# A change to a kernel

A Trainium2 kernel in raw Bass. Each change is traced through the code before it is run; then its result is given, and at the end why.

## The inputs

From the reference program:

~~~python
D_MODEL = 1024
BATCH = 1
SEQ = 512
DEPTH = 1
DEC_BATCH = 8
DEC_SEQ = 4
PAST_LEN = 2048
PAGE_SIZE = 128
DN_HEADS = 8
DN_HEAD_DIM = 128
DN_WIDTH = DN_HEADS * DN_HEAD_DIM
CONV_W = 4
DN_CONV_CH = 3 * DN_WIDTH
DN_CHUNK = 64
NSA_HEADS = 16
NSA_KV_HEADS = 2
NSA_GROUP = NSA_HEADS // NSA_KV_HEADS
NSA_HEAD_DIM = 64
NSA_WIDTH = NSA_HEADS * NSA_HEAD_DIM
NSA_KV_WIDTH = NSA_KV_HEADS * NSA_HEAD_DIM
CMP_BLOCK = 32
CMP_STRIDE = 16
CMP_RATIO = CMP_BLOCK // CMP_STRIDE
SLC_BLOCK = 64
N_SELECT = 16
WINDOW = 512
Q_BLOCK = 64
N_EXPERTS = 64
TOP_K = 6
N_GROUPS = 8
TOPK_GROUPS = 4
D_EXPERT = 256
D_SHARED = 256
ROUTED_SCALE = 2.5
MOE_BLOCK = 128
D_IN_PROJ = 4 * DN_WIDTH + 2 * DN_HEADS + NSA_WIDTH + 6 * NSA_KV_WIDTH + 3 * NSA_HEADS + 2 * D_MODEL
DEEPNORM_ALPHA = (2.0 * DEPTH) ** 0.25
DEEPNORM_BETA = (8.0 * DEPTH) ** -0.25
LN_EPS = 1e-5
RMS_EPS = 1e-6
NEG = -1e30
FORCE_BONUS = 1e6
F32 = jnp.float32
kernel_name = 'hybrid_gdn_nsa_moe_deepnorm_step'
~~~

The reference program's inputs, by name, type and shape:

~~~text
x_prompt: float32 [1, 512, 1024]
x_sample: float32 [8, 4, 1024]
cache_cmp_kv: float32 [1, 160, 128, 2, 2, 64]
cache_slc_kv: float32 [1, 160, 128, 2, 2, 64]
cache_win_kv: float32 [1, 8, 512, 2, 2, 64]
state_delta_S: float32 [1, 8, 8, 128, 128]
state_delta_conv: float32 [1, 8, 3, 3072]
page_table: int32 [8, 16]
w_in: float32 [1, 1024, 8000]
dn_conv_w: float32 [1, 4, 3072]
dn_A_log: float32 [1, 8]
dn_dt_bias: float32 [1, 8]
dn_norm_w: float32 [1, 128]
nsa_cmp_w1: float32 [1, 2, 2048, 64]
nsa_cmp_pos: float32 [1, 2, 32, 64]
nsa_cmp_w2: float32 [1, 2, 64, 64]
w_out: float32 [1, 1024, 1024]
ln1_g: float32 [1, 1024]
ln1_b: float32 [1, 1024]
w_router: float32 [1, 1024, 64]
b_router: float32 [1, 64]
w_exp_gate: float32 [1, 64, 1024, 256]
w_exp_up: float32 [1, 64, 1024, 256]
w_exp_down: float32 [1, 64, 256, 1024]
w_sh_gate: float32 [1, 1024, 256]
w_sh_up: float32 [1, 1024, 256]
w_sh_down: float32 [1, 256, 1024]
ln2_g: float32 [1, 1024]
ln2_b: float32 [1, 1024]
~~~

## The kernel

This version passes the check below. Parts that the changes do not touch are left out, as marked.

~~~python
from contextlib import ExitStack
import numpy as np
import concourse.bass as bass
from concourse import mybir
D = 1024
NP_TOK = 512
NB, NT = 8, 4
NS_TOK = NB * NT
NTOK = NP_TOK + NS_TOK
PAST, PAGE, NPOOL = 2048, 128, 160
NPG = PAST // PAGE
H, DH = 8, 128
CH = 3 * H * DH
QH, KVH, G, HD = 16, 2, 8, 64
WIN = 512
NE, DE = 64, 256
ALPHA = 2.0 ** 0.25
NEG = -1e30
P = 128
KD = D // P
NTILE = 5
# ... lines 22 to 27 left out
NCMP_P = 31
NCMP_S = 127
NBLK = 33
TOP_K = 6
ROUTED_SCALE = 2.5
ARENA = 38720
FIXED = 3
WIDE = [0, 1, 2] + [7 + 5 * n for n in range(11)]
FAR = 8192
RING = 6
GRING = 20
# ... lines 39 to 124 left out
def build(nc, io):
# ... lines 126 to 128 left out
    AX = mybir.AxisListType
    ctx = ExitStack()
    with ctx:
        def sb(name, shape, dt=fp32):
            return ctx.enter_context(nc.sbuf_tensor(name, shape, dt))
        def sem(name):
            taken.append(nc.alloc_semaphore(name=f"{name}_{stage[0]}"))
            return taken[-1]
# ... lines 137 to 154 left out
        hT = sb("hT", [P, KD, NTOK])
        kvt = sb("kvt", [P, NTILE, KVW])
        ident = sb("ident", [P, P])
# ... lines 158 to 166 left out
        arena = sb("arena", [P, ARENA])
        psum = ctx.enter_context(nc.psum_tensor("bank", [P, 8 * 512], fp32))
        banks = [psum[:, i * 512:(i + 1) * 512] for i in range(8)]
# ... lines 170 to 182 left out
        b.at = ARENA - RING * D
        wh = [b(KD, P) for _ in range(RING)]
        b.at = 0
# ... lines 186 to 196 left out
        rn = b(2, NTOK)
        gb = b(2, NTILE, P)
        kbT = b(NTOK)
        eg = b(NTOK)
        qgT = b(NTOK)
# ... lines 202 to 218 left out
        oT = b(NTOK)
        sgz = b(2, NTOK)
        cg = b(3, 27)
        assert b.at <= ARENA - RING * D, b.at
        q = Carve()
        qA = q(QH, NP_TOK)
        mgB = q(8, NTOK)
# ... lines 226 to 232 left out
        low = q.at
        q.at = low
# ... lines 235 to 244 left out
        assert q.at <= ARENA - RING * D
# ... lines 246 to 249 left out
        assert q.at <= tail
        q.at = tail
# ... lines 252 to 256 left out
        assert q.at <= ARENA, q.at
        q.at = low
# ... lines 259 to 269 left out
        at = q.at
        PTp.append(q(2, 5 * 512))
        assert q.at <= few, (q.at, few)
        q.at = at
        cmp_bias = q(4, QH, NCMP_P)
        sc_c = q(2, QH, 32)
        assert q.at <= at + 5 * 1024
        bf16 = mybir.dt.bfloat16
        flat = [v.rearrange("p k n -> p (k n)") for v in (xT, qA)]
        q.at = low
# ... lines 280 to 285 left out
        assert q.at <= few, (q.at, few)
        q.at = few
# ... lines 288 to 294 left out
        assert q.at <= tail, (q.at, tail)
        q.at = tail
# ... lines 297 to 299 left out
        assert q.at <= ARENA, q.at
        pages_at = lambda v: v.rearrange("p (g c) -> p g c", c=512)
        early = arena[:, 8192 + 8 * NTOK + NTILE * QH * 3:][:, 0:4 * 512]
# ... lines 303 to 311 left out
        spare.at = 0
        spare_flat = kvt.rearrange("p t c -> p (t c)")
        def sp_(*shape):
            n = width(shape)
            ap = spare_flat[:, spare.at:spare.at + n]
            spare.at += n
            assert spare.at <= 4 * KVW, spare.at
# ... lines 319 to 357 left out
        d.at = KD * NTOK
        x1 = d(NTILE, D)
        lnw = d(4, D)
# ... lines 361 to 363 left out
        slots, slots_half, room, far = lists[:, 0:P], lists[:, P:2 * P], lists[:, 2 * P:2 * P + NE], lists[:, 2 * P + NE:]
        bnst = d(2, 6)
        lnst = d(4)
        keep_d = d.at
        wout = [v[:, 0:KD // 2 * D].rearrange("p (k n) -> p k n", n=D) for v in flat]
        wr = d(KD, NE)
        brow = d(NE)
        tokens = d(NTILE, 3)
        before8 = d(G, G)
        routing = d(2 * NE + 2)
        rt = [d(NTILE, NE) for _ in range(6)]
# ... lines 375 to 380 stand in the diff
        shd = d(2, D)
        shs = [d(DE) for _ in range(3)]
        loads_end = d.at
        d.at = keep_d + 4000
        d.at = loads_end - 2048 - 3 * DE - 4096
# ... lines 386 to 390 left out
        key = d(NE)
        perm = d(NE)
        ranks = d(2)
# ... lines 394 to 415 stand in the diff
        y_rows = nc.dram_tensor("y_rows", (NTOK * TOP_K, D), fp32).ap()
        tk = {n: sb(n, [P, NTILE, H]) for n in ("beta", "gg", "gcum", "bg", "kd", "glast", "hbeta", "tmpa", "tmpb", "tmpc")}
        hb = sb("hb", [P, 2, H])
        page_ids = sb("page_ids", [1, NB * NPG], mybir.dt.int32)
        page_all = sb("page_all", [P, NB * NPG], mybir.dt.int32)
        pair_ids = sb("pair_ids", [P, NGRP], mybir.dt.int32)
# ... lines 422 to 430 left out
        def tok(t):
            return (t * P, P if t < 4 else NS_TOK)
# ... lines 433 to 440 left out
        xt_banked = sem("xt_banked")
# ... lines 442 to 502 left out
        h_ready = sem("h_ready")
# ... lines 504 to 508 left out
        def _(sp):
            for t, (name, dst) in enumerate((("ident", ident[:, :]), ("tri", tri[:, :]), ("tri_s", tri_s[:, :]),
# ... lines 511 to 515 left out
            w = io["w_in"][0].rearrange("(k p) n -> p k n", p=P)
# ... lines 517 to 540 left out
            blocks = [COL_QKV, COL_QKV + D, COL_QKV + 2 * D, COL_Z, COL_MG]
# ... lines 542 to 576 left out
        def _(pe):
            mm, tr = nc.tensor.matmul, nc.tensor.transpose
            pe.wait_ge(consts_in, 16 * 7)
            pe.wait_ge(x_in, 32)
            for t in range(NTILE):
                _, n = tok(t)
                for half in range(2):
# ... lines 584 to 586 left out
                    for k in range(4):
                        last = tr(banks[i % 2][:, k * P:k * P + n], xrow[0:n, t, (4 * half + k) * P:(4 * half + k + 1) * P],
                                  ident[0:n, 0:n])
                    last.then_inc(xt_banked, 1)
            pe.wait_ge(xt_ready, 2 * NTILE)
            pe.wait_ge(wkv_in, 32)
            for t in range(NTILE):
                t0, n = tok(t)
# ... lines 595 to 610 left out
            tr(banks[5][:, 0:96], y[0:96, 0, 0:P], ident[0:96, 0:96]).then_inc(cw_banked, 1)
# ... lines 612 to 637 left out
            def delta(h):
# ... lines 639 to 675 left out
                tr(b6[0:32, P:2 * P], act[:, 2, S0:], ident[:, :]).then_inc(tok_banked, 1)
# ... lines 677 to 692 left out
                tr(b6[0:32, 0:32], U[0:32, 4, 0:32], ident[0:32, 0:32]).then_inc(t_banked, 1)
# ... lines 694 to 761 left out
        def _(sc):
            actv = nc.scalar.activation
            step = Steps(sc, act_step)
            for t in range(NTILE):
                t0, n = tok(t)
                for half in range(2):
                    i = 2 * t + half
                    sc.wait_ge(xt_banked, i + 1)
# ... lines 770 to 825 left out
            def delta(h):
# ... lines 827 to 834 left out
                if h >= 1:
                    sc.wait_ge(h_ready, h)
# ... lines 837 to 1185 left out
        def _(pe):
            mm, tr = nc.tensor.matmul, nc.tensor.transpose
# ... lines 1188 to 1401 left out
            def acc_turned(job):
                pe.wait_ge(od_saved, job + 1)
                bank = turn_bank()
                tr(bank[0:HD, 0:P], acc[:, SAMPLE_JOBS[job][0]], ident[:, :]).then_inc(tr_banked, 1)
            def kept_turned(job):
# ... lines 1407 to 1409 left out
                tr(bank[0:32, 0:P], kept[:, pair % 2, 0:32], ident[:, :]).then_inc(tr_banked, 1)
# ... lines 1411 to 1720 left out
        def _(pool):
# ... lines 1722 to 1727 left out
            for g in range(NGRP):
# ... lines 1729 to 1731 left out
                nc.gpsimd.indirect_dma_start(out=ring[:, g % GRING], out_offset=None, in_=pair_pool,
                                             in_offset=bass.IndirectOffsetOnAxis(ap=pair_ids[:, g:g + 1], axis=0),
                                             bounds_check=NPOOL * 64 - 1, oob_is_err=False).then_inc(page_in[g % GRING], 16)
            slc_pool = io["cache_slc_kv"][0].rearrange("n (j b) s h d -> (n j) (b s h d)", b=2)
            def page_pair(seq, g):
                nc.gpsimd.indirect_dma_start(out=seq_rows[seq][g], out_offset=None, in_=slc_pool,
                                             in_offset=bass.IndirectOffsetOnAxis(ap=pair_ids[:, seq * 8 + g:seq * 8 + g + 1], axis=0),
                                             bounds_check=NPOOL * 64 - 1, oob_is_err=False).then_inc(slc_in[seq], 16)
# ... lines 1740 to 1769 left out
        def _(dve):
# ... lines 1771 to 1826 left out
            wide = lambda v: v.rearrange("p (h o) -> p h o", o=1).to_broadcast([P, QH, NCMP_P])
            def cmp_max(t):
# ... lines 1829 to 1835 left out
                step(V.tensor_tensor(live, live, wide(cst[t % 2]), ALU.subtract), cs_max)
            def cmp_share(t):
                live, c = sc_c[:, t % 2, :, 0:NCMP_P], cst[t % 2]
                dve.wait_ge(cs_exp, t + 1)
                step(V.tensor_reduce(c, live, AX.X, ALU.add))
                step(V.reciprocal(c, c))
                step(V.scalar_tensor_tensor(c, c, cmp_any[:, t:t + 1], g4[:, t, :, 0], ALU.mult, ALU.mult))
                step(V.tensor_tensor(live, live, wide(c), ALU.mult), cs_ready)
# ... lines 1844 to 1892 left out
            def merge(p):
                dve.wait_ge(vals_banked, p + 1)
                step(V.tensor_tensor(mgB[:, p, 0:NP_TOK], banks[6], mgB[:, p, 0:NP_TOK], ALU.mult), acc_used)
                V.tensor_tensor(hT[:, p, 0:NP_TOK], hT[:, p, 0:NP_TOK], mgB[:, p, 0:NP_TOK], ALU.add)
# ... lines 1897 to 1932 left out
            def job_max(job):
# ... lines 1934 to 1952 left out
                V.tensor_reduce(neg_s[:, b:b + 1], low_s[:, b, 0:nc_ + 1], AX.X, ALU.min).then_inc(sd_max, 1)
# ... lines 1954 to 1985 left out
            step(V.tensor_reduce(gate, g3.rearrange("p a (h b) -> p a b h", b=3), AX.X, ALU.add))
# ... lines 1987 to 2002 left out
            step(V.tensor_tensor(hT[:, :, NP_TOK:], hT[:, :, NP_TOK:], mgB[:, :, NP_TOK:], ALU.add), of_ready)
# ... lines 2004 to 2010 left out
        sh_in = sem("sh_in")
        o_banked = sem("o_banked")
        res_ready = sem("res_ready")
# ... lines 2014 to 2019 stand in the diff
        lg_banked = sem("lg_banked")
        sc_exp = sem("sc_exp")
        lg_saved = sem("lg_saved")
        mask_ready = sem("mask_ready")
# ... lines 2024 to 2030 left out
        first_in = sem("first_in")
# ... lines 2032 to 2041 left out
        def _(sp):
            sp.dma_start(x1[:, 0:4, :], io["x_prompt"][0].rearrange("(t p) d -> p t d", p=P)).then_inc(d_in, 16)
            sp.dma_start(x1[0:NS_TOK, 4, :], io["x_sample"].rearrange("b t d -> (b t) d")).then_inc(d_in, 16)
            for n, name in enumerate(("ln1_g", "ln1_b", "ln2_g", "ln2_b")):
                sp.dma_start(lnw[:, n], io[name].to_broadcast([P, D])).then_inc(d_in, 16)
            sp.dma_start(wr, io["w_router"][0].rearrange("(k p) n -> p k n", p=P)).then_inc(r_in, 16)
            sp.dma_start(brow, io["b_router"].to_broadcast([P, NE])).then_inc(r_in, 16)
            sp.dma_start(before8, io["before8"].rearrange("p (a b) -> p a b", a=G)).then_inc(r_in, 16)
            sp.dma_start(tokens, io["tokens"].rearrange("p (t c) -> p t c", c=3)).then_inc(r_in, 16)
            sp.dma_start(routing, io["routing"]).then_inc(r_in, 16)
            sp.dma_start(lists, io["lists"]).then_inc(r_in, 16)
            sp.dma_start(shgu[:, :, 0:DE], io["w_sh_gate"][0].rearrange("(k p) n -> p k n", p=P)).then_inc(sh_in, 16)
            sp.dma_start(shgu[:, :, DE:], io["w_sh_up"][0].rearrange("(k p) n -> p k n", p=P)).then_inc(sh_in, 16)
# ... lines 2055 to 2068 stand in the diff
            sp.wait_ge(first_in, 16 * 9)
        @block.tensor
        def _(pe):
            mm, tr = nc.tensor.matmul, nc.tensor.transpose
            for t in range(NTILE):
                t0, n = tok(t)
                if t >= 2:
                    pe.wait_ge(res_ready, 2 * (t - 1))
                for half in range(2):
                    for k in range(KD):
                        last = mm(banks[2 * (t % 2) + half][0:n, :], hT[:, k, t0:t0 + n], wout[k // 4][:, k % 4, half * 512:half * 512 + 512],
                                  start=(k == 0), stop=(k == KD - 1))
                last.then_inc(o_banked, 1)
            for t in range(NTILE):
                t0, n = tok(t)
                pe.wait_ge(x1_ready, t + 1)
                for half in range(2):
# ... lines 2086 to 2088 left out
                    for k in range(4):
                        last = tr(banks[4 + i % 2][:, k * P:k * P + n], x1[0:n, t, (4 * half + k) * P:(4 * half + k + 1) * P], ident[0:n, 0:n])
# ... lines 2091 to 2093 left out
            for t in range(NTILE):
                t0, n = tok(t)
                for k in range(KD):
                    last = mm(banks[6][0:n, t * NE:(t + 1) * NE], xT[:, k, t0:t0 + n], wr[:, k], start=(k == 0), stop=(k == KD - 1))
            last.then_inc(lg_banked, 1)
            pe.wait_ge(sh_in, 48)
            for t in range(NTILE):
                t0, n = tok(t)
                if t >= 1:
                    pe.wait_ge(s_h_ready, t)
                for k in range(KD):
                    last = mm(banks[0][0:n, :], xT[:, k, t0:t0 + n], shgu[:, k], start=(k == 0), stop=(k == KD - 1))
                last.then_inc(s_gu_banked, 1)
                pe.wait_ge(s_h_ready, t + 1)
                for f in range(2):
                    last = tr(banks[1][:, f * P:f * P + n], shs[1][0:n, f * P:f * P + P], ident[0:n, 0:n])
# ... lines 2110 to 2126 left out
            for t in range(NTILE):
                last = tr(banks[4 + t // 4][:, t % 4 * P:t % 4 * P + P], maskg[:, t].rearrange("p a e -> p (a e)"), ident[:, :])
# ... lines 2129 to 2141 left out
                last = mm(banks[7][:, 320:384], ones[:, :], mask[:, u], start=(u == 0), stop=(u == 4))
            last.then_inc(pos_banked, 1)
        @block.scalar
# ... lines 2145 to 2155 stand in the diff
                    i = 2 * t + half
                    sc.wait_ge(x1t_banked, i + 1)
                    actv(xT[:, 4 * half:4 * half + 4, t0:t0 + n], banks[4 + i % 2][:, :].rearrange("p (k n) -> p k n", k=4)[:, :, 0:n],
# ... lines 2159 to 2161 left out
            for t in range(NTILE):
                n = tok(t)[1]
                sc.wait_ge(s_gu_banked, t + 1)
                actv(shs[0][0:n], banks[0][0:n, 0:DE], ACT.Silu).then_inc(s_sg_ready, 1)
# ... lines 2166 to 2172 left out
        def _(dve):
# ... lines 2174 to 2176 left out
            def norm(t, i, gain, done):
                n = tok(t)[1]
                for half in range(2):
                    step(V.bn_stats(bnst[0:n, half], x1[0:n, t, half * 512:half * 512 + 512]))
                step(V.bn_aggr(lnst[0:n, 0:2], bnst[0:n]), var_ready)
                dve.wait_ge(rstd_ready, i + 1)
                step(V.tensor_scalar(x1[0:n, t], x1[0:n, t], lnst[0:n, 0:1], lnst[0:n, 3:4], ALU.subtract, ALU.mult))
                step(V.tensor_tensor(x1[0:n, t], x1[0:n, t], lnw[0:n, gain], ALU.mult))
                step(V.tensor_tensor(x1[0:n, t], x1[0:n, t], lnw[0:n, gain + 1], ALU.add), done)
            for t in range(NTILE):
                n = tok(t)[1]
                dve.wait_ge(o_banked, t + 1)
                for half in range(2):
                    cs = slice(half * 512, half * 512 + 512)
                    step(V.scalar_tensor_tensor(x1[0:n, t, cs], x1[0:n, t, cs], ALPHA, banks[2 * (t % 2) + half][0:n, :], ALU.mult, ALU.add), res_ready)
                norm(t, t, 0, x1_ready)
            dve.wait_ge(lg_banked, 1)
            dve.wait_ge(r_in, 96)
            score, sel_, tmp, tmp2, pre, pre2 = rt
            mask = sel_
            step(V.memset(score[:, 4], 0.0))
            step(V.tensor_copy(score[:, 0:4], banks[6][:, 0:4 * NE].rearrange("p (t e) -> p t e", e=NE)))
            step(V.tensor_copy(score[0:NS_TOK, 4], banks[6][0:NS_TOK, 4 * NE:5 * NE]), lg_saved)
            dve.wait_ge(x1_out, 16 * NTILE)
            for t in range(NTILE):
                n = tok(t)[1]
                dve.wait_ge(s_gu_banked, t + 1)
                dve.wait_ge(s_sg_ready, t + 1)
                step(V.tensor_tensor(shs[1][0:n], shs[0][0:n], banks[0][0:n, DE:], ALU.mult), s_h_ready)
                dve.wait_ge(s_y_banked, t + 1)
                for half in range(2):
                    cs = slice(half * 512, half * 512 + 512)
                    step(V.scalar_tensor_tensor(x1[0:n, t, cs], x1[0:n, t, cs], ALPHA, banks[2 + half][0:n, :], ALU.mult, ALU.add), s_y_added)
# ... lines 2210 to 2213 left out
            for t in range(NTILE):
                for g in range(G):
# ... lines 2216 to 2218 left out
            wide = gs.rearrange("p t (o i) -> p t o i", o=1).to_broadcast([P, NTILE, G, G])
            tall = gs.rearrange("p t (j o) -> p t j o", o=1).to_broadcast([P, NTILE, G, G])
            step(V.tensor_tensor(gr[0], wide, tall, ALU.is_gt))
            step(V.tensor_tensor(gr[1], wide, tall, ALU.is_equal))
            step(V.tensor_tensor(gr[1], gr[1], before8.rearrange("p (o j) i -> p o j i", o=1).to_broadcast([P, NTILE, G, G]), ALU.mult))
            step(V.tensor_tensor(gr[0], gr[0], gr[1], ALU.add))
            step(V.tensor_reduce(gs, gr[0], AX.X, ALU.add))
            step(V.tensor_scalar(gs, gs, 3.5, NEG, ALU.is_gt, ALU.mult))
            eight = lambda v: v.rearrange("p t (g j) -> p (t g) j", j=8)
            step(V.tensor_tensor(eight(sel_), eight(sel_), gs.rearrange("p t (g o) -> p (t g) o", o=1).to_broadcast([P, NTILE * G, 8]), ALU.add))
# ... lines 2229 to 2232 left out
            step(V.tensor_reduce(cnt, tmp, AX.X, ALU.add))
# ... lines 2234 to 2246 left out
            step(V.tensor_reduce(cnt, G_, AX.X, ALU.add))
# ... lines 2248 to 2263 left out
            step(V.tensor_reduce(ranks[:, 1:2], key, AX.X, ALU.add))
# ... lines 2265 to 2286 left out
            step(V.tensor_reduce(cnt[0:1, 0:1], key[0:1], AX.X, ALU.max))
            step(V.tensor_scalar(over_i[0:1, 0:1], cnt[0:1, 0:1], 0.0, None, ALU.is_gt))
        block_ctx.close()
# ... lines 2290 to 2296 stand in the diff
        onehot_ready = sem("onehot_ready")
        list_banked = sem("list_banked")
        vals_ready = sem("vals_ready")
        list_ready = sem("list_ready")
        xt_banked = sem("xt_banked")
# ... lines 2302 to 2305 left out
        h_ready = sem("h_ready")
        ht_banked = sem("ht_banked")
        ht_saved = sem("ht_saved")
        y_banked = sem("y_banked")
        ys_a = sem("ys_a")
# ... lines 2311 to 2316 stand in the diff
        def _(sp):
            def refill(i, b):
                sp.wait_ge(gu_banked, i + 1)
# ... lines 2320 to 2328 stand in the diff
            refill(NE - 4, 0)
        @block.gpsimd
        def _(pool):
            x1_halves = x1_rows.rearrange("n (h d) -> (n h) d", h=2)
# ... lines 2333 to 2345 stand in the diff
                if wide:
# ... lines 2347 to 2365 stand in the diff
        @block.tensor
        def _(pe):
            mm, tr = nc.tensor.matmul, nc.tensor.transpose
            def make_list(i):
                pe.wait_ge(onehot_ready, i + 1)
                if i >= 1:
                    pe.wait_ge(vals_ready, i)
                for t in range(NTILE):
# ... lines 2374 to 2385 stand in the diff
                if i >= 3:
                    pe.wait_ge(we_in[b], 32 * (i // 3))
                pe.wait_ge(xt_saved_a, i + 1)
                if i >= 1:
                    pe.wait_ge(h_ready, i)
                if i in WIDE:
# ... lines 2392 to 2402 stand in the diff
                if i >= 1:
                    pe.wait_ge(ht_saved, i)
                for f in range(2):
                    if i in WIDE:
                        last = tr(banks[3][:, f * P:(f + 1) * P], hid[:, f * P:(f + 1) * P], ident[:, :])
                    else:
                        last = tr(banks[3][:, f * 64:(f + 1) * 64], hid[64:P, f * P:(f + 1) * P], ident[64:P, 64:P])
                last.then_inc(ht_banked, 1)
            def down(i):
                b = i % 3
                if i >= 3:
                    pe.wait_ge(wd_in[b], 16 * (i // 3))
# ... lines 2415 to 2418 left out
                for f in range(2):
                    for n in range(2):
                        cols = slice(n * 512, n * 512 + 512)
                        if i in WIDE:
                            last = mm(banks[4 + n], hidT[:, f], wde[b][:, f, cols], start=(f == 0), stop=(f == 1))
                        else:
# ... lines 2425 to 2432 stand in the diff
                if i >= 1:
                    down(i - 1)
# ... lines 2435 to 2442 stand in the diff
            actv = nc.scalar.activation
            def save_rows(i):
                sc.wait_ge(xt_banked, i + 1)
                actv(xgT[:, 0:4], banks[0].rearrange("p (k n) -> p k n", k=4), ACT.Copy).then_inc(xt_saved_a, 1)
            def save_out(i):
                sc.wait_ge(y_banked, i + 1)
                if i >= 2:
                    sc.wait_ge(y_out[i % 2], 16 * (i // 2))
                actv(ys[i % 2][:, 0:512], banks[4] if i in WIDE else banks[4 + i % 2], ACT.Copy).then_inc(ys_a, 1)
            save_rows(0)
            for i in range(NE):
                sc.wait_ge(gu_banked, i + 1)
                if i >= 1:
                    sc.wait_ge(h_ready, i)
                if i in WIDE:
                    actv(sg, banks[2][:, 0:DE], ACT.Silu).then_inc(sg_ready, 1)
                else:
                    actv(sg[64:P], banks[2][0:64, 0:DE], ACT.Silu).then_inc(sg_ready, 1)
# ... lines 2461 to 2469 left out
        def _(dve):
            V = nc.vector
            def match(i):
                if i >= 2:
                    dve.wait_ge(list_banked, i - 1)
                which = slots if i in WIDE else slots_half
                V.tensor_tensor(onehot[i % 2], which.rearrange("p (o s) -> p o s", o=1).to_broadcast([P, NTILE, P]),
# ... lines 2477 to 2490 stand in the diff
            def save_out(i):
                dve.wait_ge(y_banked, i + 1)
                if i >= 2:
# ... lines 2494 to 2520 stand in the diff
        xg_in = sem("xg_in")
        y_out = sem("y_out")
        pool_turns = sem("pool_turns")
# ... lines 2524 to 2528 left out
        vals_ready = sem("vals_ready")
        room_used = sem("room_used")
        list_ready = sem("list_ready")
        xt_banked = sem("xt_banked")
# ... lines 2533 to 2535 left out
        h_ready = sem("h_ready")
# ... lines 2537 to 2542 left out
        PASSES = (NTOK + P - 1) // P - 1
        def for_each_expert(eng, expert, before=None):
# ... lines 2545 to 2549 left out
                    with eng.Fori(0, NE) as e:
                        expert(e, r * NE + e + 1)
        @block.sync
# ... lines 2553 to 2561 stand in the diff
        @block.gpsimd
        def _(pool):
            def expert(e, n):
                pool.wait_ge(list_ready, n)
                pool.sem_inc(pool_turns, 1)
                nc.gpsimd.indirect_dma_start(out=xg[0], out_offset=None, in_=x1_rows,
                                             in_offset=bass.IndirectOffsetOnAxis(ap=rows_i[:, 0, 0:1], axis=0),
                                             bounds_check=NTOK - 1, oob_is_err=False).then_inc(xg_in, 16)
                pool.wait_ge(ys_ready, n)
                pool.sem_inc(pool_turns, 1)
                nc.gpsimd.indirect_dma_start(out=y_rows, out_offset=bass.IndirectOffsetOnAxis(ap=rows_i[:, 0, 1:2], axis=0),
                                             in_=ys[0], in_offset=None,
                                             bounds_check=NTOK * TOP_K - 1, oob_is_err=False).then_inc(y_out, 16)
                pool.wait_ge(y_out, n * 16)
# ... lines 2576 to 2578 left out
        def _(pe):
            mm, tr = nc.tensor.matmul, nc.tensor.transpose
            def expert(e, n):
                pe.wait_ge(onehot_ready, n)
                for t in range(NTILE):
                    last = mm(banks[7][:, 0:9], onehot[0][:, t], Rb[:, t, :, bass.ds(e, 1)].rearrange("p c o -> p (c o)"),
                              start=(t == 0), stop=(t == NTILE - 1))
                last.then_inc(list_banked, 1)
                pe.wait_ge(xg_in, n * 16)
                for k in range(KD):
                    last = tr(banks[k // 4][:, k % 4 * P:(k % 4 + 1) * P], xg[0][:, k * P:(k + 1) * P], ident[:, :])
                last.then_inc(xt_banked, 1)
# ... lines 2591 to 2597 stand in the diff
                    last = tr(banks[3][:, f * P:(f + 1) * P], hid[:, f * P:(f + 1) * P], ident[:, :])
                last.then_inc(ht_banked, 1)
                pe.wait_ge(ht_saved, n)
                for half in range(2):
                    for f in range(2):
                        last = mm(banks[4 + half][:, :], hidT[:, f], wde[0][:, f, half * 512:half * 512 + 512], start=(f == 0), stop=(f == 1))
# ... lines 2604 to 2606 left out
        def _(sc):
            actv = nc.scalar.activation
            def expert(e, n):
                sc.wait_ge(xt_banked, n)
                actv(xgT[:, 0:4], banks[0][:, :].rearrange("p (k n) -> p k n", k=4), ACT.Copy)
                actv(xgT[:, 4:8], banks[1][:, :].rearrange("p (k n) -> p k n", k=4), ACT.Copy).then_inc(xt_saved, 1)
                sc.wait_ge(gu_banked, n)
                actv(sg, banks[2][:, 0:DE], ACT.Silu).then_inc(sg_ready, 1)
# ... lines 2615 to 2618 left out
        def _(dve):
# ... lines 2620 to 2624 left out
            def expert(e, n):
                V.tensor_tensor(onehot[0], slots.rearrange("p (o s) -> p o s", o=1).to_broadcast([P, NTILE, P]),
                                pos[:, :, bass.ds(e, 1)].to_broadcast([P, NTILE, P]), ALU.is_equal).then_inc(onehot_ready, 1)
                dve.wait_ge(list_banked, n)
                V.tensor_reduce(vals[:, 0], banks[7][:, 0:9].rearrange("p (a c) -> p c a", a=3), AX.X, ALU.add).then_inc(vals_ready, 1)
                dve.wait_ge(vals_ready, n)
# ... lines 2631 to 2637 stand in the diff
                dve.wait_ge(y_out, n * 16)
                dve.sem_inc(dve_turns, 1)
            V.tensor_tensor(pos, pos, room.rearrange("p (o e) -> p o e", o=1).to_broadcast([P, NTILE, NE]), ALU.subtract).then_inc(room_used, 1)
# ... lines 2641 to 2657 left out
        def _(sp):
            def store(t):
                sp.wait_ge(out_ready, t + 1)
                dst = io["out0"][0, t * P:(t + 1) * P] if t < 4 else io["out1"].rearrange("b t d -> (b t) d")
                sp.dma_start(dst, x1[0:tok(t)[1], t]).then_inc(out_done, 16)
            for t in range(NTILE):
                t0, n = tok(t)
                if t >= 2:
                    store(t - 2)
                sp.dma_start(y6[t % 2][0:n], y_view[t0:t0 + n]).then_inc(y_in[t % 2], 16)
# ... lines 2668 to 2671 left out
        def _(sc):
            actv = nc.scalar.activation
            step = Steps(sc, act_step)
            for t in range(NTILE):
                n = tok(t)[1]
# ... lines 2677 to 2680 left out
        def _(dve):
            step = Steps(dve, dve_step)
            V = nc.vector
            def norm(t, i, gain, done):
                n = tok(t)[1]
                for half in range(2):
                    step(V.bn_stats(bnst[0:n, half], x1[0:n, t, half * 512:half * 512 + 512]))
                step(V.bn_aggr(lnst[0:n, 0:2], bnst[0:n]), var_ready)
                dve.wait_ge(rstd_ready, i + 1)
                step(V.tensor_scalar(x1[0:n, t], x1[0:n, t], lnst[0:n, 0:1], lnst[0:n, 3:4], ALU.subtract, ALU.mult))
                step(V.tensor_tensor(x1[0:n, t], x1[0:n, t], lnw[0:n, gain], ALU.mult))
                step(V.tensor_tensor(x1[0:n, t], x1[0:n, t], lnw[0:n, gain + 1], ALU.add), done)
            for t in range(NTILE):
                n = tok(t)[1]
# ... lines 2695 to 2697 left out
                for k in range(3):
                    step(V.tensor_tensor(x1[0:n, t], x1[0:n, t], y[0:n, k], ALU.add))
                norm(t, t, 2, out_ready)
        block_ctx.close()
INS = ["x_prompt", "x_sample", "cache_cmp_kv", "cache_slc_kv", "cache_win_kv", "state_delta_S", "state_delta_conv",
       "page_table", "w_in", "dn_conv_w", "dn_A_log", "dn_dt_bias", "dn_norm_w", "nsa_cmp_w1", "nsa_cmp_pos", "nsa_cmp_w2",
       "w_out", "ln1_g", "ln1_b", "w_router", "b_router", "w_exp_gate", "w_exp_up", "w_exp_down",
       "w_sh_gate", "w_sh_up", "w_sh_down", "ln2_g", "ln2_b"]
KV = (2, KVH, HD)
OUTS = [(1, NP_TOK, D), (NB, NT, D),
# ... lines 2708 to 2713 left out
    arrays, io = {}, {}
# ... lines 2715 to 2718 left out
        io[name] = nc.dram_tensor(f"in_{name}", v.shape, mybir.dt.from_np(v.dtype), kind="ExternalInput").ap()
# ... lines 2720 to 2724 left out
~~~

## The check

Each version is built for the chip and then run in the instruction-level simulator with its race detector on. The run must end, and the outputs must be finite and agree with the reference within bounds. A version can fail by a data race, a semaphore race, a deadlock, NaN or inf, wrong values, a read of memory that it has not written, or a refusal by the build. The simulator fills memory that was never written with NaN and refuses most reads of bytes that still belong to an earlier tile.

## Change 1, to the kernel above

~~~diff
--- before.py
+++ after.py
@@ -375,6 +375,8 @@
         m8 = d(NTILE, G, 8)
         gs = d(NTILE, G)
         gr = [d(NTILE, G, G) for _ in range(2)]
+        stage_at = d.at - 5 * NTILE * NE - NTILE * G * 8 - NTILE * G - 2 * NTILE * G * G
+        x1p = [arena[:, stage_at + n * D:stage_at + n * D + D] for n in range(2)]
         v8 = d(NTILE, 8)
         cnt = d(NTILE)
         shgu = d(KD, 2 * DE)
@@ -394,22 +396,22 @@
         assert d.at <= loads_end - 2048 - 3 * DE
         d.at = ARENA - 2 * (KD * 2 * DE + 2 * D)
         assert loads_end <= d.at, (loads_end, d.at)
-        wgu = [d(KD, 2 * DE), d(KD, 2 * DE), hT.rearrange("p k n -> p (k n)")[:, 0:KD * 2 * DE].rearrange("p (k n) -> p k n", k=KD)]
+        wgu = [d(2, KD, DE), d(2, KD, DE), hT.rearrange("p k n -> p (k n)")[:, 0:KD * 2 * DE].rearrange("p (a k n) -> p a k n", a=2, k=KD)]
         wde = [d(2, D), d(2, D), spare_flat[:, 0:2 * D].rearrange("p (k n) -> p k n", k=2)]
         d.at = keep_d
         onehot = [d(NTILE * P // 2).bitcast(bf16).rearrange("p (t s) -> p t s", t=NTILE) for _ in range(2)]
-        xg = [d(D), d(D)]
+        xg = [d(D), d(D), d(D)]
         xgT = d(KD, P)
         sg = d(DE)
         hid = d(DE)
         hidT = d(2, P)
         ys = [d(D), d(D)]
-        vals = d(4, 3)
+        vals = d(6, 3)
         assert d.at <= ARENA - 2 * (KD * 2 * DE + 2 * D)
         d.at = keep_d
         y6 = [d(TOP_K, D), d(TOP_K, D)]
         assert d.at <= ARENA
-        rows_i = sb("rows_i", [P, 4, 2], mybir.dt.int32)
+        rows_i = sb("rows_i", [P, 6, 2], mybir.dt.int32)
         over_i = sb("over_i", [1, 1], mybir.dt.int32)
         expert_ids = sb("expert_ids", [1, NE], mybir.dt.int32)
         x1_rows = nc.dram_tensor("x1_rows", (NTOK, D), fp32).ap()
@@ -2014,6 +2016,7 @@
         var_ready = sem("var_ready")
         rstd_ready = sem("rstd_ready")
         x1_ready = sem("x1_ready")
+        x1p_ready = sem("x1p_ready")
         x1_out = sem("x1_out")
         x1t_banked = sem("x1t_banked")
         x1t_ready = sem("x1t_ready")
@@ -2055,14 +2058,14 @@
             sp.dma_start(shd, io["w_sh_down"][0].rearrange("(k p) n -> p k n", p=P)).then_inc(sh_in, 16)
             def first_weights(i):
                 for n, name in enumerate(("w_exp_gate", "w_exp_up")):
-                    sp.dma_start(wgu[i][:, :, n * DE:(n + 1) * DE], io[name][0, i].rearrange("(k p) n -> p k n", p=P)).then_inc(first_in, 16)
-                sp.dma_start(wde[i], io["w_exp_down"][0, i].rearrange("(k p) n -> p k n", p=P)).then_inc(first_in, 16)
+                    sp.dma_start(wgu[i][:, n], io[name][0, i].rearrange("(p k) n -> p k n", p=P)).then_inc(first_in, 16)
+                sp.dma_start(wde[i], io["w_exp_down"][0, i].rearrange("(p k) n -> p k n", p=P)).then_inc(first_in, 16)
             first_weights(0)
             first_weights(1)
             for t in range(NTILE):
                 t0, n = tok(t)
-                sp.wait_ge(x1_ready, t + 1)
-                sp.dma_start(x1_rows[t0:t0 + n], x1[0:n, t]).then_inc(x1_out, 16)
+                sp.wait_ge(x1p_ready, t + 1)
+                sp.dma_start(x1_rows[t0:t0 + n], x1p[t % 2][0:n]).then_inc(x1_out, 16)
             sp.wait_ge(o_banked, NTILE)
             first_weights(2)
             sp.wait_ge(x1_out, 16 * NTILE)
@@ -2145,11 +2148,20 @@
         def _(sc):
             actv = nc.scalar.activation
             step = Steps(sc, act_step)
+            def reorder(t):
+                n = tok(t)[1]
+                sc.wait_ge(x1_ready, t + 1)
+                if t >= 2:
+                    sc.wait_ge(x1_out, 16 * (t - 1))
+                actv(x1p[t % 2][0:n].rearrange("p (k q) -> p k q", k=KD), x1[0:n, t].rearrange("p (q k) -> p k q", k=KD), ACT.Copy).then_inc(x1p_ready, 1)
             for t in range(NTILE):
                 n = tok(t)[1]
                 sc.wait_ge(var_ready, t + 1)
                 step(actv(lnst[0:n, 2:3], lnst[0:n, 1:2], ACT.Ln, bias=eps[0:n, 1:2]))
                 actv(lnst[0:n, 3:4], lnst[0:n, 2:3], ACT.Exp, scale=-0.5).then_inc(rstd_ready, 1)
+                if t >= 1:
+                    reorder(t - 1)
+            reorder(NTILE - 1)
             for t in range(NTILE):
                 t0, n = tok(t)
                 for half in range(2):
@@ -2290,7 +2302,7 @@
         end_block()
         we_in = [sem(f"we_in{n}") for n in range(3)]
         wd_in = [sem(f"wd_in{n}") for n in range(3)]
-        xg_in = [sem("xg_in0"), sem("xg_in1")]
+        xg_in = [sem(f"xg_in{n}") for n in range(3)]
         y_out = [sem("y_out0"), sem("y_out1")]
         xg_zeroed = sem("xg_zeroed")
         pool_turns = sem("pool_turns")
@@ -2311,6 +2323,8 @@
         ys_v = sem("ys_v")
         block_ctx = ExitStack()
         block = block_ctx.enter_context(nc.Block())
+        by_pair = lambda v: v.rearrange("p (q f) -> p q f", f=2)
+        by_row = lambda v: v.rearrange("p (f q) -> p q f", f=2)
         def wide_before(i):
             return len([w for w in WIDE if w < i])
         @block.sync
@@ -2320,9 +2334,9 @@
                 e = sp.value_load(expert_ids[0:1, bass.ds(i + 3, 1)], min_val=0, max_val=NE - 1)
                 one = bass.ds(e, 1)
                 for n, name in enumerate(("w_exp_gate", "w_exp_up")):
-                    sp.dma_start(wgu[b][:, :, n * DE:(n + 1) * DE], io[name][0, one].rearrange("o (k p) n -> p (o k) n", p=P)).then_inc(we_in[b], 16)
+                    sp.dma_start(wgu[b][:, n], io[name][0, one].rearrange("o (p k) n -> p (o k) n", p=P)).then_inc(we_in[b], 16)
                 sp.wait_ge(y_banked, i + 1)
-                sp.dma_start(wde[b], io["w_exp_down"][0, one].rearrange("o (k p) n -> p (o k) n", p=P)).then_inc(wd_in[b], 16)
+                sp.dma_start(wde[b], io["w_exp_down"][0, one].rearrange("o (p k) n -> p (o k) n", p=P)).then_inc(wd_in[b], 16)
             with sp.Fori(0, (NE - 3) // 3) as it:
                 for b in range(3):
                     refill(3 * it + b, b)
@@ -2333,13 +2347,13 @@
             y_halves = y_rows.rearrange("n (h d) -> (n h) d", h=2)
             def gather(i):
                 pool.wait_ge(list_ready, i + 1)
-                if i >= 2:
-                    pool.wait_ge(xt_banked, i - 1)
+                if i >= 3:
+                    pool.wait_ge(xt_banked, i - 2)
                 pool.sem_inc(pool_turns, 1)
                 wide = i in WIDE
-                nc.gpsimd.indirect_dma_start(out=xg[i % 2] if wide else xg[i % 2][:, 0:512], out_offset=None, in_=x1_rows if wide else x1_halves,
-                                             in_offset=bass.IndirectOffsetOnAxis(ap=rows_i[:, i % 4, 0:1], axis=0),
-                                             bounds_check=NTOK * (1 if wide else 2) - 1, oob_is_err=False).then_inc(xg_in[i % 2], 16)
+                nc.gpsimd.indirect_dma_start(out=xg[i % 3] if wide else xg[i % 3][:, 0:512], out_offset=None, in_=x1_rows if wide else x1_halves,
+                                             in_offset=bass.IndirectOffsetOnAxis(ap=rows_i[:, i % 6, 0:1], axis=0),
+                                             bounds_check=NTOK * (1 if wide else 2) - 1, oob_is_err=False).then_inc(xg_in[i % 3], 16)
             def scatter(i):
                 pool.wait_ge(ys_a, i + 1)
                 wide = i in WIDE
@@ -2347,19 +2361,19 @@
                     pool.wait_ge(ys_v, wide_before(i) + 1)
                 pool.sem_inc(pool_turns, 1)
                 nc.gpsimd.indirect_dma_start(out=y_rows if wide else y_halves,
-                                             out_offset=bass.IndirectOffsetOnAxis(ap=rows_i[:, i % 4, 1:2], axis=0),
+                                             out_offset=bass.IndirectOffsetOnAxis(ap=rows_i[:, i % 6, 1:2], axis=0),
                                              in_=ys[i % 2] if wide else ys[i % 2][:, 0:512], in_offset=None,
                                              bounds_check=NTOK * TOP_K * (1 if wide else 2) - 1, oob_is_err=False).then_inc(y_out[i % 2], 16)
-            for u in range(2):
+            for u in range(3):
                 nc.gpsimd.memset(xg[u], 0.0).then_inc(xg_zeroed, 1)
-            pool.wait_ge(xg_zeroed, 2)
-            gather(0)
-            gather(1)
+            pool.wait_ge(xg_zeroed, 3)
+            for i in range(3):
+                gather(i)
             for i in range(NE):
                 if i >= 1:
                     scatter(i - 1)
-                if i + 2 < NE:
-                    gather(i + 2)
+                if i + 3 < NE:
+                    gather(i + 3)
             scatter(NE - 1)
             pool.wait_ge(y_out[0], 16 * NE // 2)
             pool.wait_ge(y_out[1], 16 * NE // 2)
@@ -2374,12 +2388,12 @@
                     last = mm(banks[7][:, 0:9], onehot[i % 2][:, t], Rb[:, t, :, i], start=(t == 0), stop=(t == NTILE - 1))
                 last.then_inc(list_banked, 1)
             def turn(i):
-                pe.wait_ge(xg_in[i % 2], 16 * (i // 2 + 1))
+                pe.wait_ge(xg_in[i % 3], 16 * (i // 3 + 1))
                 if i >= 1:
                     pe.wait_ge(xt_saved_a, i)
                     pe.wait_ge(xt_saved_v, max(wide_before(i), 1))
                 for k in range(KD if i in WIDE else 4):
-                    last = tr(banks[k // 4][:, k % 4 * P:(k % 4 + 1) * P], xg[i % 2][:, k * P:(k + 1) * P], ident[:, :])
+                    last = tr(banks[k // 4][:, k % 4 * P:(k % 4 + 1) * P], xg[i % 3][:, k * P:(k + 1) * P], ident[:, :])
                 last.then_inc(xt_banked, 1)
             def gate_up(i):
                 b = i % 3
@@ -2392,11 +2406,11 @@
                     pe.wait_ge(xt_saved_v, wide_before(i) + 1)
                 for k in range(KD):
                     if i in WIDE:
-                        last = mm(banks[2], xgT[:, k], wgu[b][:, k], start=(k == 0), stop=(k == KD - 1))
+                        last = mm(banks[2].rearrange("p (a n) -> p a n", a=2), xgT[:, k], wgu[b][:, :, k], start=(k == 0), stop=(k == KD - 1))
                     else:
                         for n in range(2):
                             last = mm(banks[2][n * 64:n * 64 + 64, 0:DE], xgT[:, k % 4, k // 4 * 64:k // 4 * 64 + 64],
-                                      wgu[b][:, k, n * DE:n * DE + DE], start=(k == 0), stop=(k == KD - 1))
+                                      wgu[b][:, n, k], start=(k == 0), stop=(k == KD - 1))
                 last.then_inc(gu_banked, 1)
             def turn_hidden(i):
                 pe.wait_ge(h_ready, i + 1)
@@ -2425,8 +2439,8 @@
                             last = mm(banks[4 + i % 2][n * 64:n * 64 + 64, :], hidT[:, 0, f * 64:f * 64 + 64], wde[b][:, f, cols],
                                       start=(f == 0), stop=(f == 1))
                 last.then_inc(y_banked, 1)
-            make_list(0)
-            make_list(1)
+            for i in range(3):
+                make_list(i)
             turn(0)
             for i in range(NE):
                 gate_up(i)
@@ -2435,8 +2449,8 @@
                 turn_hidden(i)
                 if i + 1 < NE:
                     turn(i + 1)
-                if i + 2 < NE:
-                    make_list(i + 2)
+                if i + 3 < NE:
+                    make_list(i + 3)
             down(NE - 1)
         @block.scalar
         def _(sc):
@@ -2477,14 +2491,14 @@
                                 pos[:, :, i:i + 1].to_broadcast([P, NTILE, P]), ALU.is_equal).then_inc(onehot_ready, 1)
             def keep_list(i):
                 dve.wait_ge(list_banked, i + 1)
-                if i >= 4:
-                    dve.wait_ge(y_out[i % 2], 16 * (i // 2 - 1))
-                V.tensor_reduce(vals[:, i % 4], banks[7][:, 0:9].rearrange("p (a c) -> p c a", a=3), AX.X, ALU.add).then_inc(vals_ready, 1)
+                if i >= 6:
+                    dve.wait_ge(y_out[i % 2], 16 * (i // 2 - 2))
+                V.tensor_reduce(vals[:, i % 6], banks[7][:, 0:9].rearrange("p (a c) -> p c a", a=3), AX.X, ALU.add).then_inc(vals_ready, 1)
                 dve.wait_ge(vals_ready, i + 1)
                 if i in WIDE:
-                    V.tensor_scalar(rows_i[:, i % 4], vals[:, i % 4, 0:2], -0.5, FAR / 2.0, ALU.mult, ALU.add).then_inc(list_ready, 1)
+                    V.tensor_scalar(rows_i[:, i % 6], vals[:, i % 6, 0:2], -0.5, FAR / 2.0, ALU.mult, ALU.add).then_inc(list_ready, 1)
                 else:
-                    V.tensor_scalar(rows_i[:, i % 4], vals[:, i % 4, 0:2], -1.0, far, ALU.mult, ALU.add).then_inc(list_ready, 1)
+                    V.tensor_scalar(rows_i[:, i % 6], vals[:, i % 6, 0:2], -1.0, far, ALU.mult, ALU.add).then_inc(list_ready, 1)
             def save_rows(i):
                 dve.wait_ge(xt_banked, i + 1)
                 V.tensor_copy(xgT[:, 4:8], banks[1].rearrange("p (k n) -> p k n", k=4)).then_inc(xt_saved_v, 1)
@@ -2494,27 +2508,28 @@
                     dve.wait_ge(y_out[i % 2], 16 * (i // 2))
                 V.tensor_copy(ys[i % 2][:, 512:], banks[5]).then_inc(ys_v, 1)
             match(0)
-            keep_list(0)
             match(1)
-            keep_list(1)
-            match(2)
+            for i in range(3):
+                keep_list(i)
+                match(i + 2)
             save_rows(0)
             for i in range(NE):
                 dve.wait_ge(sg_ready, i + 1)
                 if i >= 1:
                     dve.wait_ge(ht_banked, i)
                 if i in WIDE:
-                    V.scalar_tensor_tensor(hid, sg, vals[:, i % 4, 2:3], banks[2][:, DE:], ALU.mult, ALU.mult).then_inc(h_ready, 1)
+                    V.scalar_tensor_tensor(by_row(hid), by_pair(sg), vals[:, i % 6, 2:3], by_pair(banks[2][:, DE:]), ALU.mult, ALU.mult).then_inc(h_ready, 1)
                 else:
-                    V.scalar_tensor_tensor(hid[64:P], sg[64:P], vals[64:P, i % 4, 2:3], banks[2][64:P, 0:DE], ALU.mult, ALU.mult).then_inc(h_ready, 1)
+                    V.scalar_tensor_tensor(by_row(hid[64:P]), by_pair(sg[64:P]), vals[64:P, i % 6, 2:3], by_pair(banks[2][64:P, 0:DE]),
+                                           ALU.mult, ALU.mult).then_inc(h_ready, 1)
                 if i >= 1 and i - 1 in WIDE:
                     save_out(i - 1)
                 if i + 1 in WIDE:
                     save_rows(i + 1)
                 if i + 3 < NE:
-                    match(i + 3)
-                if i + 2 < NE:
-                    keep_list(i + 2)
+                    keep_list(i + 3)
+                if i + 5 < NE:
+                    match(i + 5)
         block_ctx.close()
         end_block()
         w_in = sem("w_in")
@@ -2553,9 +2568,9 @@
         def _(sp):
             def expert(e, n):
                 one = bass.ds(sp.value_load(expert_ids[0:1, bass.ds(e, 1)], min_val=0, max_val=NE - 1), 1)
-                sp.dma_start(wgu[0][:, :, 0:DE], io["w_exp_gate"][0, one].rearrange("o (k p) n -> p (o k) n", p=P)).then_inc(w_in, 16)
-                sp.dma_start(wgu[0][:, :, DE:], io["w_exp_up"][0, one].rearrange("o (k p) n -> p (o k) n", p=P)).then_inc(w_in, 16)
-                sp.dma_start(wde[0], io["w_exp_down"][0, one].rearrange("o (k p) n -> p (o k) n", p=P)).then_inc(w_in, 16)
+                sp.dma_start(wgu[0][:, 0], io["w_exp_gate"][0, one].rearrange("o (p k) n -> p (o k) n", p=P)).then_inc(w_in, 16)
+                sp.dma_start(wgu[0][:, 1], io["w_exp_up"][0, one].rearrange("o (p k) n -> p (o k) n", p=P)).then_inc(w_in, 16)
+                sp.dma_start(wde[0], io["w_exp_down"][0, one].rearrange("o (p k) n -> p (o k) n", p=P)).then_inc(w_in, 16)
                 sp.wait_ge(y_banked, n)
                 sp.sem_inc(sp_turns, 1)
             for_each_expert(sp, expert)
@@ -2591,7 +2606,7 @@
                 pe.wait_ge(w_in, n * 48)
                 pe.wait_ge(xt_saved, n)
                 for k in range(KD):
-                    last = mm(banks[2][:, :], xgT[:, k], wgu[0][:, k], start=(k == 0), stop=(k == KD - 1))
+                    last = mm(banks[2].rearrange("p (a n) -> p a n", a=2), xgT[:, k], wgu[0][:, :, k], start=(k == 0), stop=(k == KD - 1))
                 last.then_inc(gu_banked, 1)
                 pe.wait_ge(h_ready, n)
                 for f in range(2):
@@ -2631,7 +2646,7 @@
                 V.tensor_scalar(rows_i[:, 0], vals[:, 0, 0:2], -0.5, FAR / 2.0, ALU.mult, ALU.add).then_inc(list_ready, 1)
                 dve.wait_ge(sg_ready, n)
                 dve.wait_ge(list_ready, n)
-                V.scalar_tensor_tensor(hid, sg, vals[:, 0, 2:3], banks[2][:, DE:], ALU.mult, ALU.mult).then_inc(h_ready, 1)
+                V.scalar_tensor_tensor(by_row(hid), by_pair(sg), vals[:, 0, 2:3], by_pair(banks[2][:, DE:]), ALU.mult, ALU.mult).then_inc(h_ready, 1)
                 dve.wait_ge(y_banked, n)
                 V.tensor_copy(ys[0][:, 0:512], banks[4][:, :])
                 V.tensor_copy(ys[0][:, 512:], banks[5][:, :]).then_inc(ys_ready, 1)
~~~

### Trace

1. Hunks, in the diff's order.
 - Layout: `x1p`, two 1024-column views at `stage_at` in `arena`.
 - `wgu` becomes [2, KD, DE]; `xg` has three slots; `vals` and `rows_i` have six.
 - New semaphore `x1p_ready`.
 - SP: first weights viewed `(p k)`; `x1_rows` is stored from `x1p[t % 2]` after `x1p_ready`.
 - ACT: `reorder(t)` copies x1 permuted into `x1p[t % 2]`, waiting on `x1_ready` and `x1_out`.
 - Expert block: three `xg_in` semaphores, `by_pair`/`by_row`, refills viewed `(p k)`, gathers three ahead, lists three ahead, matches five ahead, moduli 3 and 6.
 - Second pass: the same weight views, matmul form and `by_row(hid)`.

2. Where does `x1p` lie? `rt` is six tiles of 5*64 = 320, `m8` 320, `gs` 40, `gr` 640. Subtracting 1600+320+40+640 from the end of `gr` gives the start of `rt[1]`. The 2048 columns reach through `rt[5]` (1600), `m8` (1920), `gs` (1960) and 88 columns into `gr`. `rt[0]`, which is `score`, stays clear. Before `dve.wait_ge(x1_out, 16 * NTILE)` the DVE writes only `score`; the printed writers of `sel_`, `gs` and `gr` come later. The overlap is closed by that full wait.

3. Does the permutation agree? `x1p[k*128+q] = x1[q*8+k]`. Transposed chunk k puts feature q*8+k on partition q, and weights viewed `(p k)` put row p*8+k at [p, k]. In the narrow form the first half row holds k 0..3 and the second k 4..7, matching `k % 4`, `k // 4`. For hidden, `by_row(hid)` puts h[2q+f] at f*128+q, and `wde[p, f]` is row 2p+f. The second pass uses the same views. Values agree.

4. Are the new operands legal? The wide matmul writes [128, 2, 256] in one 2 KiB bank from a moving operand of [128, 2, 256]: 512 columns. The 64-partition multiply keeps `hid`, `sg`, `vals` and the bank at partition 64. The ACT copy steps 8 elements within a partition. In the refill, `(o k)` merges o of size 1 with k; the passing code merges a size-1 o with an unmatched stride in `"p c o -> p (c o)"`, so a size-1 axis is accepted there.

5. Space: 640 + 3072 + 1024 + 256 + 256 + 256 + 2048 + 18 = 7570 columns from `keep_d`, about 1030 more than before. `keep_d` is 13568 plus small tiles, some in omitted lines; the limit is 38720 - 12288 = 26432. Growth is small against the gap. Whether a table that outlives routing sits in the added columns depends on omitted lines 386 to 390.

6. Gather ring. `gather(3)` waits `xt_banked` >= 1, the finish of `turn(0)` on `xg[0]`; `gather(63)` waits 61, `turn(60)`. `turn(i)` waits `xg_in[i % 3]` for 16*(i//3+1): 16 at i=0, 32 at i=3, 352 at i=63. The next DMA on a slot's semaphore is issued only after a transpose that already waited for the earlier count. No two gathers share a semaphore in flight.

7. Lists. DVE order is match 0, 1, keep 0, match 2, keep 1, match 3, keep 2, match 4, then `keep_list(i+3)`, `match(i+5)`. `match(4)` needs `list_banked` 3, which `keep_list(2)` has already seen. PE iteration 0 reaches `make_list(3)` after `turn(1)`; DVE supplies `h_ready` first and waits for list 3 afterwards. No cycle appears; at i=60 `keep_list(63)` is the last, and at i=58 `match(63)`.

8. Can `rows_i` slot i % 6 be overwritten early? `keep_list(6)` waits `y_out[0]` >= 16, scatter 0; `keep_list(7)` waits `y_out[1]` >= 16, scatter 1; `keep_list(62)` waits 16*29, covering scatter 56. Could scatter 2 help meet the 16? `save_out(2)` waits `y_out[0]` >= 16 before raising the semaphore that scatter 2 needs, so scatter 2 cannot be in flight with scatter 0. That count is unambiguous.

9. The staging of `x1p` deserves the same question. ACT: `if t >= 2: sc.wait_ge(x1_out, 16 * (t - 1))`. SP issues DMA t after `sp.wait_ge(x1p_ready, t + 1)`, each with `.then_inc(x1_out, 16)`. At t=2 the wait is for 16, meant as DMA 0 having left `x1p[0]`. Beforehand ACT ran `reorder(0)` and `reorder(1)`, so `x1p_ready` is 2 and SP is free to issue DMA 1. Does anything make SP wait for DMA 0 before DMA 1? The loop holds only the `x1p_ready` wait. DMAs 0 and 1 can both be in flight, both incrementing `x1_out`.

10. Does issue on one SP queue settle it? The Trainium skill's DMA page says a DMA's increment is gathered from up to 16 engines that finish independently, that completion is not FIFO per issuing engine, and that two DMAs in flight sharing a semaphore let a wait pass before the earlier has fully landed. Ten increments of DMA 0 plus six of DMA 1 make 16, while DMA 0 may still be reading `x1p[0]` as `reorder(2)` writes it. At t=3 the wait for 32 can mix DMAs 1 and 2; at t=4 the wait for 48 can mix 2 and 3. The former uses of `x1_out` waited for the total, 80, where mixing cannot matter. The slots behind `we_in[b]` and `y_in[t % 2]` have a semaphore per slot; here two slots share one.

11. Deadlock around the staging: `reorder(t-1)` follows the `rstd_ready` increment of t, and `x1_ready` t precedes DVE's `norm(t)` on its own queue. `x1_out` depends only on SP. It ends.

12. Weighing: layout, permutation, ring counts and list order hold on the printed lines. The fault is the partial-count wait on `x1_out` at t=2..4, present on every schedule as a wait that different DMAs' increments can meet; the overwrite of `x1p` behind it is its consequence. The forecast is a semaphore-race report in the routing block. The remaining doubt is whether the detector treats two DMAs on one SP queue as ordered.

Verdict before the run: it fails with a semaphore race (chance of passing: 27 in 100).

### Result

The version failed with a semaphore race.

~~~text
SemaphoreRace: Activation (I-10485) waits for semaphore $112 x1_out_2 >= 16, which can be met by SP (I-10126) (incremented it to 16) and also by SP (I-10128) (incremented it to 32): on hardware the wait may pass after either.
~~~

## Trying a fix

Steps 9 and 10 found it: the Activation wait `x1_out_2 >= 16` is `reorder(2)`'s, and SP I-10126 and I-10128 are stores 0 and 1. A repair must order each store after the preceding store's completion; waiting in SP's loop leaves every total of 80 unchanged.

~~~diff
--- before.py
+++ after.py
@@ -2066,4 +2066,6 @@
                 t0, n = tok(t)
                 sp.wait_ge(x1p_ready, t + 1)
+                if t >= 1:
+                    sp.wait_ge(x1_out, 16 * t)
                 sp.dma_start(x1_rows[t0:t0 + n], x1p[t % 2][0:n]).then_inc(x1_out, 16)
             sp.wait_ge(o_banked, NTILE)
~~~

Store t is now issued only after `x1_out` reaches 16 * t, so its increments follow everything that ACT's waits for 16, 32 and 48 count. Store t - 1 needs nothing later from SP, so no cycle appears, and the total stays 80. No space changes. The remaining risk is a second fault hidden so far, above all a left-out ACT line writing into `rt[1]` to `rt[5]` while `x1p` is live; the printed expert-loop counts hold. Chance of passing: 82 in 100.

The patched version passed the check.

The run confirms that the race report is gone and that no second fault appears in the simulator; the patched version was not run on a chip. The patch cures the fault with more order than needed: ACT needs only store t - 2 to be complete, while SP now completes store t - 1 before issuing store t. It gives up the overlap between successive `x1_rows` stores, but keeps both staging slots and ACT's copy beside a store. The sentence before the patch that a repair must order each store after the preceding one is too strong: one semaphore for each staging slot would also do, because store t is issued only after `reorder(t)` has passed its wait on that slot. The sentence about the increments of store t holds only for the stores that a given wait does not count: store 1, for one, is itself counted by the waits for 32 and 48.

## Why change 1 failed

The deciding rule is in the Trainium skill's DMA page: two DMAs in flight on one semaphore can let a wait pass before the earlier one has landed. An increment that a wait did not count is safe when it is ordered after that wait or after the increments counted. Before the change, the printed stores went directly from `x1`, and the printed waits on this semaphore asked only for the full total, where mixing could not matter.

By the skill page a chip could be harmed: `reorder(2)` could overwrite `x1p[0]` while store 0 still reads it (not run).

The trace in hindsight. The forecast of the trace was right, and steps 9 and 10 decided it.

Step 2 is false in "the DVE writes only `score`": before that wait it also writes `x1`, `bnst` and `lnst`, none of them in the staging columns. Step 11 is false in "`x1_out` depends only on SP": SP first waits for `x1p_ready`, which Activation raises; the needed values, 1 to 3, are raised before each wait, so no cycle follows.

Step 5 left the added columns to omitted lines; the patched version leaves the layout and rings unchanged and passes. The result settles step 12's doubt: the detector does not treat the increments of one semaphore by two stores that SP issues with no wait between them as ordered.

To carry over. When a change stages stores through alternating buffers and waits for part of a semaphore's total before reusing one, check whether a store that the wait does not count can increment the same semaphore before the wait has passed and before the counted stores are complete.
